# A change to a kernel

A Trainium2 kernel in raw Bass. Each change is traced through the code before it is run; then its result is given, and at the end why.

## The inputs

From the reference program:

~~~python
D_MODEL = 1024
BATCH = 1
SEQ = 2048
DEPTH = 1
DEC_BATCH = 8
DEC_SEQ = 4
PAST_LEN = 4096
PAGE_SIZE = 128
R_HEADS = 8
R_HEAD_DIM = 64
R_WIDTH = R_HEADS * R_HEAD_DIM
DECAY_RANK = 64
ICLR_RANK = 64
SHIFT_WIDTH = 3 * R_WIDTH + DECAY_RANK + ICLR_RANK
GN_EPS = 64e-5
A_HEADS = 8
A_KV_HEADS = 2
A_HEAD_DIM = 64
A_WIDTH = A_HEADS * A_HEAD_DIM
A_GROUP = A_HEADS // A_KV_HEADS
KV_WIDTH = A_KV_HEADS * A_HEAD_DIM
IDX_HEADS = 8
IDX_DIM = 32
TOPK_MAX = 256
Q_BLOCK = 128
PLE_DIM = 256
RMS_EPS = 1e-6
SPLITS = (SHIFT_WIDTH, R_WIDTH, A_WIDTH, KV_WIDTH, KV_WIDTH, IDX_HEADS * IDX_DIM, IDX_DIM, IDX_HEADS, A_WIDTH, D_MODEL, D_MODEL)
N_IN_COLS = SHIFT_WIDTH + R_WIDTH + 2 * A_WIDTH + 2 * KV_WIDTH + IDX_HEADS * IDX_DIM + IDX_DIM + IDX_HEADS + 2 * D_MODEL
kernel_name = "rwkv7_dsa_gated_hybrid_step"
_drawn_inputs = setup_inputs
def setup_inputs(seed: int = 0) -> dict:
    key = jax.random.key(seed)
    ks = jax.random.split(key, 32)
    f32 = jnp.float32
    nrm = lambda i, shape, scale: jax.random.normal(ks[i], shape, f32) * scale
    n_pages = PAST_LEN // PAGE_SIZE
    n_used = DEC_BATCH * n_pages
    n_phys = (n_used * 5) // 4
    perm = jax.random.permutation(ks[0], n_phys)
    page_table = perm[:n_used].reshape(DEC_BATCH, n_pages).astype(jnp.int32)
    return {
        'x_prompt': nrm(1, (BATCH, SEQ, D_MODEL), 1.0),
        'x_sample': nrm(2, (DEC_BATCH, DEC_SEQ, D_MODEL), 1.0),
        'p_prompt': nrm(3, (DEPTH, BATCH, SEQ, PLE_DIM), 1.0),
        'p_sample': nrm(4, (DEPTH, DEC_BATCH, DEC_SEQ, PLE_DIM), 1.0),
        'state_rwkv': nrm(5, (DEPTH, DEC_BATCH, R_HEADS, R_HEAD_DIM, R_HEAD_DIM), 0.5),
        'state_shift': nrm(6, (DEPTH, DEC_BATCH, SHIFT_WIDTH), 1.0),
        'cache_kv': nrm(7, (DEPTH, n_phys, PAGE_SIZE, 2, A_KV_HEADS, A_HEAD_DIM), 1.0),
        'cache_idx_k': nrm(8, (DEPTH, n_phys, PAGE_SIZE, IDX_DIM), 1.0),
        'page_table': page_table,
        'g_pre': 1.0 + nrm(9, (DEPTH, D_MODEL), 0.1),
        'w_in': nrm(10, (DEPTH, D_MODEL, N_IN_COLS), D_MODEL ** -0.5),
        'mu_shift': jax.random.uniform(ks[11], (DEPTH, SHIFT_WIDTH), f32),
        'w0': nrm(12, (DEPTH, R_WIDTH), 0.5),
        'w2': nrm(13, (DEPTH, DECAY_RANK, R_WIDTH), DECAY_RANK ** -0.5),
        'a0': nrm(14, (DEPTH, R_WIDTH), 0.1),
        'a2': nrm(15, (DEPTH, ICLR_RANK, R_WIDTH), ICLR_RANK ** -0.5),
        'k_k': 1.0 + nrm(16, (DEPTH, R_WIDTH), 0.1),
        'k_a': 1.0 + nrm(17, (DEPTH, R_WIDTH), 0.1),
        'r_k': nrm(18, (DEPTH, R_HEADS, R_HEAD_DIM), 0.1),
        'lnx_g': 1.0 + nrm(19, (DEPTH, R_WIDTH), 0.1),
        'lnx_b': nrm(20, (DEPTH, R_WIDTH), 0.01),
        'w_out_rwkv': nrm(21, (DEPTH, R_WIDTH, D_MODEL), R_WIDTH ** -0.5),
        'w_out_dsa': nrm(22, (DEPTH, A_WIDTH, D_MODEL), A_WIDTH ** -0.5),
        'w_out': nrm(23, (DEPTH, D_MODEL, D_MODEL), D_MODEL ** -0.5),
        'g_post': 1.0 + nrm(24, (DEPTH, D_MODEL), 0.1),
        'w_ple': nrm(25, (DEPTH, PLE_DIM, D_MODEL), PLE_DIM ** -0.5),
        'w_ple_gate': nrm(26, (DEPTH, D_MODEL, D_MODEL), D_MODEL ** -0.5),
    }
def setup_inputs(seed=0):
    import zlib
    import numpy as np
    out = dict(_drawn_inputs(seed))
    spreads = {}
    factors = {'k_k': 2.72, 'lnx_b': 8.0}
    for name, (base, spread) in spreads.items():
        noise = np.random.default_rng([zlib.crc32(name.encode()), seed]).standard_normal(out[name].shape)
        drawn = base * np.exp(spread * noise) if base else spread * noise
        out[name] = __import__('jax').numpy.asarray(drawn.astype(out[name].dtype))
    for name, factor in factors.items():
        out[name] = (out[name] * factor).astype(out[name].dtype)
    return out
~~~

## The kernel

This version passes the check below. Parts that the changes do not touch are left out, as marked.

~~~python
import concourse.bass as bass
import concourse.mybir as mybir
import numpy as np
from contextlib import ExitStack
F32 = mybir.dt.float32
BF16 = mybir.dt.bfloat16
I32 = mybir.dt.int32
U8 = mybir.dt.uint8
ALU = mybir.AluOpType
ACT = mybir.ActivationFunctionType
AX = mybir.AxisListType
D, T, PL = 1024, 2048, 256
SB, ST, PAST, PAGE = 8, 4, 4096, 128
NS = SB * ST
RH, HD, RW, SHIFT = 8, 64, 512, 1664
AH, KVH, G = 8, 2, 4
# ... lines 17 to 19 left out
P = 128
KD = D // P
NT = T // P
TG = T // 512
HT_W = T + NS
Z_SHIFT, Z_GR, Z_Q, Z_K, Z_V, Z_QI, Z_KW, Z_GA, Z_MR, Z_MA, NB = 0, 13, 17, 21, 22, 23, 25, 26, 30, 38, 46
# ... lines 26 to 46 left out
        self.eng, self.sem, self.n = eng, sem, 0
    def link(self, ins):
        self.n += 1
        ins.then_inc(self.sem, 1)
        self.eng.wait_ge(self.sem, self.n)
# ... lines 52 to 61 left out
class Stage:
# ... lines 63 to 72 left out
    def sb(self, name, shape, dt=F32):
        return self.ctx.enter_context(self.nc.sbuf_tensor(f"{self.name}_{name}", shape, dt))
    def ps(self, name, shape=(P, 512), dt=F32):
        return self.ctx.enter_context(self.nc.psum_tensor(f"{self.name}_{name}", list(shape), dt))
    def sem(self, name):
        self.used.append(self.nc.alloc_semaphore(f"{self.name}_{name}"))
        return self.used[-1]
    def sems(self, name, n):
        return [self.sem(f"{name}{i}") for i in range(n)]
    def block(self):
        return self.ctx.enter_context(self.nc.Block())
# ... lines 84 to 86 left out
        pt = s.ps("pt")
        loaded, zeroed, made, turned = s.sem("loaded"), s.sem("zeroed"), s.sem("made"), s.sem("turned")
        copied = s.sem("copied")
        block = s.block()
        @block.sync
        def _(sp):
            for name, (row, n) in PR.items():
                src = t[name].rearrange("l h d -> l (h d)") if name == "r_k" else t[name]
                sp.dma_start(rows[row:row + n, :], src.rearrange("l (k p) -> (l k) p", p=P)).then_inc(loaded, 16)
# ... lines 96 to 122 left out
        def _(pe):
            pe.wait_ge(loaded, 16 * len(PR))
            pe.wait_ge(made, 1)
            pe.transpose(pt[:, 0:NPAR], rows[:, :], k.ident[0:NPAR, 0:NPAR]).then_inc(turned, 1)
        @block.vector
        def _(dve):
            dve.wait_ge(turned, 1)
            dve.tensor_copy(k.param[:, :], pt[:, 0:NPAR]).then_inc(copied, 1)
            dve.wait_ge(copied, 1)
            r = PR["k_a"][0]
            dve.tensor_scalar(k.one_ka[:, :], k.param[:, r:r + 4], -1.0, 1.0, ALU.mult, ALU.add).then_inc(copied, 1)
# ... lines 134 to 142 left out
        scaled, turned, put = s.sems("scaled", 2), s.sems("turned", 2), s.sems("put", 2)
        block = s.block()
# ... lines 145 to 147 left out
        def _(sp):
            for n in range(NT):
                sp.dma_start(x[:, n, :], rows[n]).then_inc(x_in[n], 16)
            sp.dma_start(x[0:NS, NT, :], t["x_sample"].rearrange("b s d -> (b s) d")).then_inc(x_in[NT], 16)
# ... lines 152 to 171 left out
        def _(pe):
            def turn(i, it, m):
                pe.wait_ge(scaled[i], it + 1)
                pe.wait_ge(put[i], it * 2 + 1)
                for j in range(KD):
                    last = pe.transpose(tp[i][j // 4][:, (j % 4) * m:(j % 4 + 1) * m], xn[i][0:m, j * P:(j + 1) * P],
                                        k.ident[0:m, 0:m])
                last.then_inc(turned[i], 1)
            for i in range(2):
                pe.sem_inc(turned[i], 1)
            with pe.Fori(0, NT // 2) as it:
                for i in range(2):
                    turn(i, it, P)
            turn(0, NT // 2, NS)
# ... lines 186 to 202 left out
def stage_project(nc, t, k, h_t, z_t, z_s, name, runs, vector_work=None):
# ... lines 204 to 212 left out
        stored = s.sems("stored", TG)
        extra = vector_work(s) if vector_work else None
        block = s.block()
# ... lines 216 to 236 left out
        def _(sp):
            def load(u, j, col, width, n, load_n):
                sp.wait_ge(projected[TG], n + 1)
                sp.dma_start(w[u][:, :, 0:width], w_rows[:, :, bass.ds(col, width)]).then_inc(w_in[u], 16)
            each(sp, load)
# ... lines 242 to 279 left out
def stage_keys(nc, t, k, z_t, z_s, w_idx, w_idx_s):
    with Stage(nc, "key") as s:
# ... lines 282 to 286 left out
        z_in, turned, copied, stored = s.sems("z_in", 2), s.sems("turned", 2), s.sems("copied", 2), s.sems("stored", 2)
        packed, zeroed, finished = s.sem("packed"), s.sem("zeroed"), s.sem("finished")
        block = s.block()
        blocks = (Z_K, Z_V, Z_KW)
        kv = t["kv_prompt"].rearrange("l b s a h d -> (l b s) (a h d)")
# ... lines 292 to 308 left out
            def turn(src, i, m):
                for a, j in enumerate(blocks):
                    n = block_columns(j)[1]
                    last = pe.transpose(tp[i][0:m, a * P:a * P + n], src[0:n, a, 0:m], k.ident[0:n, 0:n])
                last.then_inc(turned[i], 1)
# ... lines 314 to 344 left out
        def _(act):
            def store(i, it, m, kv_rows, ik_rows):
                act.wait_ge(copied[i], it * 2 + 4)
                act.dma_start(kv_rows, tok[i][0:m, 0:2 * P]).then_inc(stored[i], 16)
                act.dma_start(ik_rows, tok[i][0:m, 2 * P:2 * P + ID]).then_inc(stored[i], 16)
# ... lines 350 to 356 left out
def score_base(g):
    return 4 * 512 * (g * (g + 1) // 2)
SCORE_W = score_base(TG)
def score_slice(b):
    g = b // 4
    return score_base(g) + (b % 4) * 512 * (g + 1)
def stage_index(nc, t, k, z_t, w_idx, scores):
    with Stage(nc, "idx") as s:
# ... lines 365 to 370 left out
        zeroed = s.sem("zeroed")
        block = s.block()
        qi_rows = z_t[Z_QI:Z_QI + 2].rearrange("j p c -> p j c")
        def slices(eng, body):
# ... lines 375 to 383 left out
        def _(sp):
            for r in range(4):
                sp.dma_start(ki[32 * r:32 * r + 32, :], z_t[Z_KW, 0:ID, 1:1 + T]).then_inc(ki_in, 16)
            sp.wait_ge(zeroed, 2)
            with sp.Fori(0, NT // 2) as it:
                for i in range(2):
                    sp.wait_ge(qi_free[i], it + 1)
                    for r in range(4):
                        row = slice(32 * r, 32 * r + 32)
                        sp.dma_start(qi[i][row, r::4, :], qi_rows[row, :, bass.ds(it * 256 + i * P + 1, P)])\
                          .then_inc(qi_in[i], 16)
        @block.gpsimd
        def _(pool):
            for i in range(2):
                pool.memset(qi[i][:, :, :], 0.0).then_inc(zeroed, 1)
        @block.tensor
        def _(pe):
# ... lines 401 to 403 left out
            def body(i, j, g, sl, n):
                for h in range(IH):
                    pe.wait_ge(relued[h], n + 1)
                    pe.matmul(dot[h][:, :], qi[i][:, h, :], ki[:, 512 * sl:512 * sl + 512],
                              start=True, stop=True).then_inc(dotted[h], 1)
# ... lines 409 to 420 left out
        def _(act):
            for h in range(IH):
                act.sem_inc(relued[h], 1)
            def body(i, j, g, sl, n):
                for h in range(IH):
                    act.wait_ge(dotted[h], n + 1)
                    act.wait_ge(summed[h], n + 1)
                    act.activation(rel[h][:, :], dot[h][:, :], ACT.Relu).then_inc(relued[h], 1)
            slices(act, body)
        @block.vector
        def _(dve):
            for h in range(IH):
                dve.sem_inc(summed[h], 1)
            def body(i, j, g, sl, n):
# ... lines 435 to 448 left out
def top_k_work(nc, k, scores, part):
    def prepare(s):
        thr, cand, sign, real = (s.sb(n, [P, NT], I32) for n in ("thr", "cand", "sign", "real"))
        bit, kept = s.sb("bit", [P, 1], I32), s.sb("kept", [P, NT], I32)
        count, need = s.sb("count", [P, NT]), s.sb("need", [P, NT])
# ... lines 454 to 457 left out
        first = TOPK // P
# ... lines 459 to 462 left out
        def run(block):
            @block.vector
            def _(dve):
# ... lines 466 to 494 left out
                for b in range(NT):
# ... lines 496 to 502 left out
                    th = realf[:, b:b + 1]
# ... lines 504 to 525 left out
                with dve.Fori(0, 32):
# ... lines 527 to 529 left out
                    chain.link(dve.tensor_reduce(s_total[:, :], s_quarter[:, :], AX.X, ALU.add))
# ... lines 531 to 537 left out
                chain.link(dve.tensor_reduce(s_total[:, :], s_quarter[:, :], AX.X, ALU.add))
                chain.link(dve.tensor_scalar(s_left[:, 0:1], s_total[:, :], -1.0, float(TOPK), ALU.mult, ALU.add))
# ... lines 540 to 542 left out
                for j, (at, _) in enumerate(QUARTERS):
                    chain.mark(dve.tensor_copy(s_need[at, :], s_left[:, j:j + 1]))
                chain.link(dve.tensor_scalar(tie[:, 0:LQ], part[:, :], s_realf, None, ALU.is_equal))
                chain.link(dve.tensor_tensor_scan(rank[:, 0:LQ], tie[:, 0:LQ], tie[:, 0:LQ], 0.0, ALU.add, ALU.max))
                chain.link(dve.scalar_tensor_tensor(tie[:, 0:LQ], rank[:, 0:LQ], s_need[:, :], tie[:, 0:LQ], ALU.is_le, ALU.mult))
                chain.link(dve.scalar_tensor_tensor(part[:, :], part[:, :], s_realf, tie[:, 0:LQ], ALU.is_gt, ALU.add))
# ... lines 549 to 749 stand in the diff
    def __init__(self, s, k, m, w2a2):
        self.k, self.m, self.w2a2 = k, m, w2a2
        self.E = [P, 4, m]
        (self.kk0, self.sq, self.kk, self.kka, self.lw, self.rate, self.mix, self.kx, self.bonus, self.norm) = (
# ... lines 754 to 763 left out
    def par(self, name, n=4):
        r = PR[name][0]
        return self.k.param[:, r:r + n, None].to_broadcast([P, n, self.m])
    def shift(self, dve, it, prev, cur):
# ... lines 768 to 798 left out
    def inverse_norm(self, dve, it):
        dve.wait_ge(self.f_sqrt, it + 1)
        dve.reciprocal(self.norm[:, :, :], self.norm[:, :, :]).then_inc(self.f_inv, 1)
# ... lines 802 to 854 left out
class GroupNorm:
    def __init__(self, s, k, m):
        self.k, self.m = k, m
        E = [P, 4, m]
        self.y, self.ysq, self.mean, self.gate, self.gth, self.bias = (
            s.sb("g_" + n, E) for n in ("y", "ysq", "mean", "gate", "gth", "bias"))
# ... lines 861 to 893 left out
    def inverse(self, dve, it):
# ... lines 895 to 898 left out
    def finish(self, eng, it, out):
# ... lines 900 to 910 left out
def stage_rwkv(nc, t, k, z_t, y_t):
    C = 32
    NC = P // C
    with Stage(nc, "rwk") as s:
# ... lines 915 to 917 left out
        zg = s.sb("zg", [P, 4, P])
        f = RwkvFeatures(s, k, P, w2a2)
        g = GroupNorm(s, k, P)
        E = [P, 4, P]
# ... lines 922 to 925 left out
        kt, bt = s.sb("kt", E), s.sb("bt", E)
# ... lines 927 to 938 left out
        y_out = s.sb("y_out", E)
        sem = {}
# ... lines 941 to 945 left out
        S = sem
        block = s.block()
        z_rows = z_t[0:13].rearrange("j p c -> p j c")
        g_rows = z_t[Z_GR:Z_GR + 4].rearrange("j p c -> p j c")
        y_rows = y_t[0].rearrange("j p c -> p j c")
# ... lines 951 to 1005 left out
            def turn(src, dst):
                for p in range(4):
                    last = pe.transpose(dst[:, p * P:(p + 1) * P], src[:, p, :], k.ident[:, :])
                last.then_inc(S["turned"], 1)
# ... lines 1010 to 1323 left out
        def sb(name, shape):
            return ctx.enter_context(nc.sbuf_tensor(name, shape, F32, side="right"))
# ... lines 1326 to 1344 left out
        sq, x2, th, y = s.sb("sq", [P, D], BF16), s.sb("x2", [P, D]), s.sb("th", [P, D]), s.sb("y", [P, D])
        ssq, rstd = s.sb("ssq", [P, 2]), s.sb("rstd", [P, 2])
        po = [s.ps(f"po{i}", [P, D]) for i in range(2)]
        pw, pg = s.ps("pw", [P, D]), s.ps("pg", [P, D])
        yr_in, x_in, p_in = (s.sem(n) for n in ("yr_in", "x_in", "p_in"))
        m_ld, m_th, branched, half, m_ok = (s.sems("m_ld", 2), s.sems("m_th", 2), s.sem("branched"), s.sem("half"),
                                            s.sem("m_ok"))
        part_ok, y_used, y_free = s.sem("part_ok"), s.sem("y_used"), s.sem("y_free")
        o_ok, sq_ok, rms_ok, inv_ok, n_ok, x2_ok, xt_ok, xt_c, p_ok, p_c, pw_ok, g_ok, th_ok, s_ok, out_ok, stored = (
            s.sem(n) for n in ("o_ok", "sq_ok", "rms_ok", "inv_ok", "n_ok", "x2_ok", "xt_ok", "xt_c", "p_ok", "p_c", "pw_ok",
                               "g_ok", "th_ok", "s_ok", "out_ok", "stored"))
        block = s.block()
        y_rows = y_t.rearrange("a j p c -> p (a j) c")
# ... lines 1358 to 1531 left out
def stage_rwkv_sample(nc, t, k, z_s, y_s, weights):
    with Stage(nc, "rws") as s:
# ... lines 1534 to 1538 left out
        before = s.sb("before", [SB, SHIFT])
        prev, cur = s.sb("prev", [P, 13, NS]), s.sb("cur", [P, 13, NS])
        zg = s.sb("zg", [P, 4, NS])
        last_t, shift = s.sb("last_t", [P, 13, SB]), before
# ... lines 1543 to 1552 left out
        ld, st_in, ready, shifted, shift_c, turned, tok_ok, sc_ok, q_in, stepped, yt_ok, y_in, yturn, outs = (
            s.sem(n) for n in ("ld", "st_in", "ready", "shifted", "shift_c", "turned", "tok_ok", "sc_ok", "q_in", "stepped",
                               "yt_ok", "y_in", "yturn", "outs"))
        fed, dec_ok, packed = s.sem("fed"), s.sem("dec_ok"), s.sem("packed")
        block = s.block()
# ... lines 1558 to 1589 left out
        E = [P, 32, HD]
# ... lines 1591 to 1593 left out
        def _(pool):
            for i in range(ST):
                pool.wait_ge(state_ok, i + 1)
                pool.tensor_tensor(fresh[:, :, :], st[:, :, :], keys(1, i), ALU.mult).then_inc(grown, 1)
                pool.tensor_tensor(vk[:, :, :], v32[:, i, :, None].to_broadcast(E), keys(2, i), ALU.mult).then_inc(grown, 1)
                pool.wait_ge(grown, 3 * i + 2)
                pool.tensor_tensor(fresh[:, :, :], fresh[:, :, :], vk[:, :, :], ALU.add).then_inc(grown, 1)
# ... lines 1601 to 1691 left out
def stage_sample_index(nc, t, k, z_s, w_idx_s, part):
    NPG = PAST // PAGE
# ... lines 1694 to 1704 left out
        wcol, sel = s.sb("wcol", [P, 2]), s.sb("sel", [P, 2, NS])
# ... lines 1706 to 1711 left out
        tab_in, pg_in, pg_free, wc_in, made, zeroed = (s.sem("tab_in"), s.sems("pg_in", 2), s.sems("pg_free", 2), s.sem("wc_in"),
                                                       s.sem("made"), s.sem("zeroed"))
        set_up, qb_ok, turned, copied, dotted, relued = (s.sem(n) for n in ("set_up", "qb_ok", "turned", "copied", "dotted",
                                                                            "relued"))
        new_ok, new_c, summed, added, step = (s.sem(n) for n in ("new_ok", "new_c", "summed", "added", "step"))
        pages_asked, pages_asked2, pg_in2 = s.sem("pages_asked"), s.sem("pages_asked2"), s.sems("pg_in2", 2)
        block = s.block()
# ... lines 1719 to 1849 left out
def stage_sample_bias(nc, t, k, part, bias_t):
    NPG = PAST // PAGE
    with Stage(nc, "sbi") as s:
        sc = s.sb("sc", [NS, L_S])
        turn = s.ps("turn", [P, 2048])
        step, joined, turned = s.sem("step"), s.sem("joined"), s.sem("turned")
        block = s.block()
        @block.tensor
        def _(pe):
            pe.wait_ge(joined, 1)
            for c in range(NPG + 1):
                n = P if c < NPG else ST
                last = pe.transpose(turn[0:n, c * NS:(c + 1) * NS], sc[:, c * P:c * P + n], k.ident[0:NS, 0:NS])
            last.then_inc(turned, 1)
        @block.vector
        def _(dve):
            chain = Chain(dve, step)
            for at, keys in QUARTERS:
                chain.mark(dve.tensor_copy(sc[:, keys], part[at, :]))
            chain.mark(dve.memset(bias_t[:, NPG, :], LOW))
            chain.catch_up()
            dve.sem_inc(joined, 1)
            dve.wait_ge(turned, 1)
            chain.mark(dve.tensor_copy(bias_t[:, 0:NPG, :], turn[:, 0:NPG * NS].rearrange("p (n c) -> p n c", c=NS)))
            chain.link(dve.tensor_copy(bias_t[0:ST, NPG, :], turn[0:ST, NPG * NS:(NPG + 1) * NS]))
def stage_sample_attend(nc, t, k, z_s, bias_t, y_s):
    NPG = PAST // PAGE
    NPH = t["cache_kv"].shape[1]
    NK = NPG + 1
    BUFS = 4
    with Stage(nc, "sat") as s:
        oc = nc.dram_tensor("sat_oc", [SB, NS, HD], F32).ap()
        table = s.sb("table", [1, SB * NPG], I32)
        kv = [s.sb(f"kv{i}", [P, NPG, 2 * P]) for i in range(BUFS)]
        kt = [s.sb(f"kt{i}", [P, NPG, P]) for i in range(2)]
        q_all, qb = s.sb("q_all", [P, SB, ST, KVH, G]), s.sb("qb", [P, NS])
        k_new, v_new = s.sb("k_new", [P, ST]), s.sb("v_new", [ST, SB, P])
        sm, pt = s.sb("sm", [P, NK, NS]), s.sb("pt", [P, NK, NS])
        mx, mrow, diag, top = s.sb("mx", [P, NS]), s.sb("mrow", [NS, 1]), s.sb("diag", [NS, NS]), s.sb("top", [P, NS])
# ... lines 1889 to 1891 left out
        row = s.sb("row", [NS, 1], I32)
        rowf = s.sb("rowf", [NS, 1])
        ya, zg, th, gate = s.sb("ya", [NS, RW]), s.sb("zg", [P, 4, NS]), s.sb("th", [P, 4, NS]), s.sb("gate", [P, 4, NS])
        ptr = s.ps("ptr", [P, 1024])
        ps = s.ps("ps", [P, 1536])
        pm, po, pd = s.ps("pm"), s.ps("po"), s.ps("pd")
        tab_in, kv_in, kv_free, vn_in, made = s.sem("tab_in"), s.sems("kv_in", BUFS), s.sems("kv_free", BUFS), s.sem("vn_in"), s.sem("made")
        kv_in2 = s.sems("kv_in2", BUFS)
        sem = {n: s.sem(n) for n in ("set_up", "step", "qb_ok", "turned", "copied", "scored", "masked", "mxd", "mx_t", "dg",
                                     "topp", "cent", "expd", "summed", "pvd", "dend", "o_ok", "stored", "ya_in", "yt", "thd",
                                     "pages", "pages2")}
        S = sem
        block = s.block()
# ... lines 1905 to 1938 left out
        def _(pe):
            pe.wait_ge(S["set_up"], 1)
            pe.wait_ge(vn_in, 16)
            with pe.Fori(0, SB // BUFS) as it:
                def turn(i):
                    b = it * BUFS + i
                    pe.wait_ge(kv_in[i], it * (8 * NPG) + 8 * NPG)
                    pe.wait_ge(kv_in2[i], it * (8 * NPG) + 8 * NPG)
                    for c in range(NPG // 4):
                        pe.wait_ge(S["copied"], b * (NPG // 4) + (c + 1))
                        o_ = 512 * (c % 2)
                        for a in range(4):
                            last = pe.transpose(ptr[:, o_ + a * P:o_ + (a + 1) * P], kv[i][:, 4 * c + a, 0:P], k.ident[:, :])
                        last.then_inc(S["turned"], 1)
# ... lines 1953 to 1981 left out
        def _(act):
            for sem_ in (S["copied"], S["copied"], S["expd"]):
                act.sem_inc(sem_, 1)
            with act.Fori(0, SB // BUFS) as it:
                for i in range(BUFS):
# ... lines 1987 to 1992 left out
                    for e in ([i - 1] if i else []) + ([i] if i == BUFS - 1 else []):
                        act.wait_ge(S["cent"], it * BUFS + (e + 1))
                        act.activation(pt[:, :, :], sm[:, :, :], ACT.Exp, scale=float(HD ** -0.5)).then_inc(S["expd"], 1)
            act.wait_ge(S["set_up"], 1)
            act.activation(th[:, :, :], zg[:, :, :], ACT.Tanh, scale=0.5).then_inc(S["thd"], 1)
        @block.vector
        def _(dve):
            for sem_ in (S["scored"], S["masked"], S["o_ok"]):
# ... lines 2001 to 2019 left out
            with dve.Fori(0, SB) as b:
# ... lines 2021 to 2024 left out
                dve.wait_ge(S["scored"], b + 2)
                bb = bias_t[:, :, bass.ds(b * ST, ST)]
                dve.wait_ge(S["expd"], b + 1)
                dve.tensor_tensor(sm[:, 0:NPG, :].rearrange("p n (t h) -> p n t h", t=ST),
                                  ps[:, 0:NPG * NS].rearrange("p (n t h) -> p n t h", n=NPG, t=ST),
                                  bb[:, 0:NPG, :, None].to_broadcast([P, NPG, ST, AH]), ALU.add).then_inc(S["masked"], 1)
                dve.tensor_tensor(sm[0:ST, NPG, :].rearrange("p (t h) -> p t h", t=ST),
                                  ps[0:ST, 1024:1024 + NS].rearrange("p (t h) -> p t h", t=ST),
                                  bb[0:ST, NPG, :, None].to_broadcast([ST, ST, AH]), ALU.add).then_inc(S["masked"], 1)
                dve.wait_ge(S["masked"], b * 2 + 3)
                dve.tensor_reduce(mx[:, :], sm[:, :, :].rearrange("p n c -> p c n"), AX.X, ALU.max).then_inc(S["mxd"], 1)
                dve.wait_ge(S["mx_t"], b + 1)
                chain.link(dve.tensor_reduce(mrow[:, :], pm[0:NS, 0:P], AX.X, ALU.max))
                dve.tensor_scalar(diag[:, :], k.ident[0:NS, 0:NS], mrow[:, 0:1], None, ALU.mult).then_inc(S["dg"], 1)
                dve.wait_ge(S["topp"], b + 1)
                chain.link(dve.tensor_copy(top[:, :], pm[:, 256:256 + NS]))
                dve.tensor_tensor(sm[:, :, :], sm[:, :, :], top[:, None, :].to_broadcast([P, NK, NS]), ALU.subtract)\
                   .then_inc(S["cent"], 1)
                dve.wait_ge(S["expd"], b + 2)
                dve.tensor_reduce(part[:, :], pt[:, :, :].rearrange("p n c -> p c n"), AX.X, ALU.add).then_inc(S["summed"], 1)
                dve.wait_ge(S["dend"], b + 1)
                chain.link(dve.reciprocal(inv[:, :], pd[0:NS, 0:1]))
                dve.wait_ge(S["pvd"], b + 1)
                dve.scalar_tensor_tensor(o_m[:, :], po[0:NS, 0:P], inv[:, :], own[:, :], ALU.mult, ALU.mult).then_inc(S["o_ok"], 1)
                dve.wait_ge(S["o_ok"], b * 4 + 2)
                dve.tensor_tensor(o[:, bass.ds(b, 1), :], o_m[:, None, 0:64], o_m[:, None, 64:128], ALU.add).then_inc(S["o_ok"], 1)
                chain.restart()
                dve.wait_ge(S["o_ok"], b * 4 + 3)
                dve.sem_inc(S["o_ok"], 2)
            dve.wait_ge(S["thd"], 1)
            chain.link(dve.scalar_tensor_tensor(gate[:, :, :], th[:, :, :], 1.0, zg[:, :, :], ALU.add, ALU.mult))
# ... lines 2056 to 2061 stand in the diff
    z_t = nc.dram_tensor("z_t", [NB, P, T + 1], F32).ap()
    y_t = nc.dram_tensor("y_t", [2, 4, P, T], F32).ap()
    with ExitStack() as ctx:
        k = Constants()
        def const(name, shape, dt=F32):
            return ctx.enter_context(nc.sbuf_tensor(name, shape, dt))
        k.ident, k.identb, k.heads = const("ident", [P, P]), const("identb", [P, P], BF16), const("heads", [P, P])
# ... lines 2069 to 2082 left out
        stage_project(nc, t, k, h_t, z_t, z_s, "pa", [(Z_K, 5, 1)])
        stage_keys(nc, t, k, z_t, z_s, w_idx, w_idx_s)
        stage_sample_index(nc, t, k, z_s, w_idx_s, part)
        scores = wide.enter_context(nc.sbuf_tensor("scores", [P, SCORE_W], F32))
        stage_index(nc, t, k, z_t, w_idx, scores)
        stage_project(nc, t, k, h_t, z_t, z_s, "pb", [(0, 3, 7), (Z_GA, 4, 5)], top_k_work(nc, k, scores, part))
        model.close()
        with nc.sbuf_tensor("bias_t", [P, PAST // PAGE + 1, NS], F32, side="right") as bias_t:
# ... lines 2091 to 2117 left out
        t[name] = nc.dram_tensor(f"out_{name}", shape, mb.dt.from_np(np.dtype("float32")), kind="ExternalOutput").ap()
# ... lines 2119 to 2121 left out
~~~

## The check

Each version is built for the chip and then run in the instruction-level simulator with its race detector on. The run must end, and the outputs must be finite and agree with the reference within bounds. A version can fail by a data race, a semaphore race, a deadlock, NaN or inf, wrong values, a read of memory that it has not written, or a refusal by the build. The simulator fills memory that was never written with NaN and refuses most reads of bytes that still belong to an earlier tile.

## Change 1, to the kernel above

~~~diff
--- before.py
+++ after.py
@@ -549,201 +549,6 @@
                 chain.link(dve.tensor_scalar(part[:, :], part[:, :], -1.0, -LOW, ALU.add, ALU.mult))
         return run
     return prepare
-def stage_attend(nc, t, k, z_t, scores, y_t):
-    with Stage(nc, "att") as s:
-        kt = s.sb("kt", [P, KVH, T])
-        v = s.sb("v", [P, NT, P])
-        qt = s.sb("qt", [P, AH, P])
-        zg = s.sb("zg", [P, 4, P])
-        th, gate, y = s.sb("th", [P, 4 * P]), s.sb("gate", [P, 4 * P]), s.sb("y", [P, AH * HD])
-        bias = s.sb("bias", [P, T])
-        seen = [s.sb(f"seen{i}", [P, T]) for i in range(2)]
-        prob = [s.sb(f"prob{i}", [P, T]) for i in range(2)]
-        prob_t = s.sb("prob_t", [P, 4, 512])
-        y_out = s.sb("y_out", [P, 4 * P])
-        top, shift = s.sb("top", [P, AH]), s.sb("shift", [P, AH])
-        total, inverse = s.sb("total", [P, AH]), s.sb("inverse", [P, AH])
-        ps = s.ps("ps", [P, T])
-        pt = [s.ps(f"pt{i}") for i in range(2)]
-        po = [s.ps(f"po{i}") for i in range(2)]
-        kv_in, q_in, zg_in = s.sem("kv_in"), s.sem("q_in"), s.sem("zg_in")
-        scored, s_read, topped, expd, p_used = (s.sem(n) for n in ("scored", "s_read", "topped", "expd", "p_used"))
-        turned, copied = s.sems("turned", 2), s.sems("copied", 2)
-        weighed = s.sem("weighed")
-        biased, inv_ok, y_ok, y_turned, y_done = (s.sem(n) for n in ("biased", "inv_ok", "y_ok", "y_turned", "y_done"))
-        tanhed, gated, stored, q_free = s.sem("tanhed"), s.sem("gated"), s.sem("stored"), s.sem("q_free")
-        may_read, y_free = s.sem("may_read"), s.sem("y_free")
-        zeroed, bias_free = s.sem("zeroed"), s.sem("bias_free")
-        block = s.block()
-        scale = float(HD ** -0.5)
-        q_rows = z_t[Z_Q:Z_Q + 4].rearrange("j p c -> p j c")
-        g_rows = z_t[Z_GA:Z_GA + 4].rearrange("j p c -> p j c")
-        y_rows = y_t[1].rearrange("j p c -> p j c")
-        def blocks(eng, body):
-            body(0, 0, 0, 0, True)
-            for g in range(TG):
-                with eng.Fori(0 if g else 1, 4) as j:
-                    body(j, g, j + 4 * g, j * (8 * (g + 1)) + 16 * g * (g + 1), False)
-        @block.sync
-        def _(sp):
-            for kv in range(KVH):
-                for half in range(2):
-                    sp.dma_start(kt[64 * half:64 * half + 64, kv, :], z_t[Z_K, 64 * kv:64 * kv + 64, 1:1 + T])\
-                      .then_inc(kv_in, 16)
-            sp.dma_start(v[:, :, :], t["kv_prompt"].rearrange("l b (n p) a h d -> p (l b n) a (h d)", p=P)[:, :, 1, :])\
-              .then_inc(kv_in, 16)
-            sp.wait_ge(zeroed, 1)
-            with sp.Fori(0, NT) as b:
-                sp.wait_ge(q_free, b + 1)
-                for half in range(2):
-                    row = slice(64 * half, 64 * half + 64)
-                    sp.dma_start(qt[row, half::2, :], q_rows[row, :, bass.ds(b * P + 1, P)]).then_inc(q_in, 16)
-                sp.wait_ge(y_done, b + 1)
-                sp.dma_start(zg[:, :, :], g_rows[:, :, bass.ds(b * P + 1, P)]).then_inc(zg_in, 16)
-        @block.tensor
-        def _(pe):
-            pe.sem_inc(q_free, 1)
-            for _ in range(2):
-                pe.sem_inc(p_used, 1)
-            for _ in range(4):
-                pe.sem_inc(weighed, 1)
-            pe.wait_ge(kv_in, 16 * (2 * KVH + 1))
-            def score(h, g, b):
-                pe.wait_ge(s_read, b * AH + (h + 1))
-                for sl in range(g + 1):
-                    last = pe.matmul(ps[:, 512 * sl:512 * sl + 512], qt[:, h, :], kt[:, h // G, 512 * sl:512 * sl + 512], start=True, stop=True)
-                last.then_inc(scored, 1)
-            def turn(h, c, g, b, u):
-                q = h * (g + 1) + c
-                if c == 0:
-                    pe.wait_ge(expd, b * AH + (h + 3))
-                pe.wait_ge(copied[q % 2], u + (q // 2 + 1))
-                for i in range(4):
-                    last = pe.transpose(pt[q % 2][:, P * i:P * i + P], prob[h % 2][:, 512 * c + P * i:512 * c + P * i + P],
-                                        k.ident[:, :])
-                last.then_inc(turned[q % 2], 1)
-                if c == g:
-                    pe.wait_ge(turned[q % 2], u + (q // 2 + 1))
-                    pe.sem_inc(p_used, 1)
-            def weigh(h, c, g, b, u):
-                q = h * (g + 1) + c
-                pe.wait_ge(copied[q % 2], u + (q // 2 + 2))
-                if c == 0 and h % 4 == 0:
-                    pe.wait_ge(y_done, b + 1)
-                for i in range(4):
-                    last = pe.matmul(po[h // 4][:, 64 * (h % 4):64 * (h % 4) + 64], prob_t[:, q % 4, P * i:P * i + P],
-                                     v[:, 4 * c + i, 64 * (h // G):64 * (h // G) + 64],
-                                     start=(c == 0 and i == 0), stop=(c == g and i == 3))
-                last.then_inc(weighed, 1)
-            def turn_output(b):
-                pe.wait_ge(y_ok, b * 2 + 2)
-                for i in range(4):
-                    last = pe.transpose(po[0][:, P * i:P * i + P], y[:, P * i:P * i + P], k.ident[:, :])
-                last.then_inc(y_turned, 1)
-            def body(j, g, b, u, first):
-                half = j * (4 * (g + 1)) + 8 * g * (g + 1)
-                pe.wait_ge(q_in, b * 32 + 32)
-                score(0, g, b)
-                if not first:
-                    turn_output(b - 1)
-                for h in range(AH):
-                    if h + 1 < AH:
-                        score(h + 1, g, b)
-                        if h + 1 == AH - 1:
-                            pe.wait_ge(scored, b * AH + AH)
-                            pe.sem_inc(q_free, 1)
-                    turn(h, 0, g, b, half)
-                    for c in range(g + 1):
-                        if c < g:
-                            turn(h, c + 1, g, b, half)
-                        weigh(h, c, g, b, half)
-            blocks(pe, body)
-            turn_output(NT - 1)
-        @block.scalar
-        def _(act):
-            for _ in range(2):
-                act.sem_inc(expd, 1)
-            for i in range(2):
-                act.sem_inc(copied[i], 1)
-            def exp(h, g, b):
-                n = 512 * (g + 1)
-                act.wait_ge(topped, b * AH + (h + 1))
-                act.wait_ge(p_used, b * AH + (h + 1))
-                act.activation(prob[h % 2][:, 0:n], seen[h % 2][:, 0:n], ACT.Exp, bias=shift[:, h:h + 1], scale=scale,
-                               accum_out=total[:, h:h + 1]).then_inc(expd, 1)
-            def body(j, g, b, u, first):
-                half = j * (4 * (g + 1)) + 8 * g * (g + 1)
-                act.wait_ge(inv_ok, b + 1)
-                exp(0, g, b)
-                act.wait_ge(zg_in, b * 16 + 16)
-                act.wait_ge(gated, b + 1)
-                act.activation(th[:, :], zg[:, :, :].rearrange("p a c -> p (a c)"), ACT.Tanh, scale=0.5)\
-                   .then_inc(tanhed, 1)
-                for h in range(AH):
-                    for c in range(g + 1):
-                        q = h * (g + 1) + c
-                        act.wait_ge(turned[q % 2], half + (q // 2 + 1))
-                        act.wait_ge(weighed, u + (q + 1))
-                        act.activation(prob_t[:, q % 4, :], pt[q % 2][:, :], ACT.Copy).then_inc(copied[q % 2], 1)
-                    if h + 1 < AH:
-                        exp(h + 1, g, b)
-            blocks(act, body)
-        @block.vector
-        def _(dve):
-            for sem in (s_read, inv_ok, y_done, gated):
-                dve.sem_inc(sem, 1)
-            dve.sem_inc(y_free, 1)
-            def finish(b):
-                dve.wait_ge(y_turned, b + 1)
-                dve.wait_ge(gated, b + 2)
-                dve.wait_ge(y_free, b + 1)
-                dve.scalar_tensor_tensor(y_out[:, :], po[0][:, :], 0.5, gate[:, :], ALU.mult, ALU.mult).then_inc(y_done, 1)
-            def body(j, g, b, u, first):
-                n = 512 * (g + 1)
-                for h in range(AH):
-                    dve.wait_ge(expd, b * AH + (h + 1))
-                    dve.wait_ge(scored, b * AH + (h + 1))
-                    if h == 0:
-                        dve.wait_ge(biased, b + 1)
-                    dve.sem_inc(may_read, 1)
-                    dve.tensor_tensor_reduce(seen[h % 2][:, 0:n], ps[:, 0:n], bias[:, 0:n], 1.0, -3.4e38, ALU.add, ALU.max,
-                                             accum_out=top[:, h:h + 1]).then_inc(s_read, 1)
-                    dve.wait_ge(s_read, b * AH + (h + 2))
-                    dve.tensor_scalar(shift[:, h:h + 1], top[:, h:h + 1], -scale, None, ALU.mult).then_inc(topped, 1)
-                    if h == 0 and not first:
-                        finish(b - 1)
-                    if h == 1:
-                        dve.wait_ge(tanhed, b + 1)
-                        dve.scalar_tensor_tensor(gate[:, :], th[:, :], 1.0, zg[:, :, :].rearrange("p a c -> p (a c)"),
-                                                 ALU.add, ALU.mult).then_inc(gated, 1)
-                dve.wait_ge(expd, b * AH + (AH + 2))
-                dve.reciprocal(inverse[:, :], total[:, :]).then_inc(inv_ok, 1)
-                dve.wait_ge(inv_ok, b + 2)
-                for i in range(2):
-                    dve.wait_ge(weighed, u + (4 * (g + 1) * (i + 1) + 4))
-                    dve.tensor_tensor(y[:, 256 * i:256 * i + 256].rearrange("p (h d) -> p h d", h=4),
-                                      po[i][:, 0:256].rearrange("p (h d) -> p h d", h=4),
-                                      inverse[:, 4 * i:4 * i + 4, None].to_broadcast([P, 4, HD]), ALU.mult).then_inc(y_ok, 1)
-            blocks(dve, body)
-            finish(NT - 1)
-        @block.gpsimd
-        def _(pool):
-            pool.memset(qt[:, :, :], 0.0).then_inc(zeroed, 1)
-            def store(b):
-                pool.wait_ge(y_done, b + 2)
-                pool.dma_start(y_rows[:, :, bass.ds(b * P, P)], y_out[:, :].rearrange("p (a c) -> p a c", a=4))\
-                    .then_inc(stored, 16)
-                pool.wait_ge(stored, b * 16 + 16)
-                pool.sem_inc(y_free, 1)
-            def body(j, g, b, u, first):
-                n = 512 * (g + 1)
-                pool.wait_ge(s_read, b * AH + 1)
-                pool.sem_inc(bias_free, 1)
-                pool.tensor_copy(bias[:, 0:n], scores[:, bass.ds(j * n + score_base(g), n)]).then_inc(biased, 1)
-                if not first:
-                    store(b - 1)
-            blocks(pool, body)
-            store(NT - 1)
 def decay_scale():
     return -float(np.exp(-0.5))
 class RwkvFeatures:
@@ -2056,6 +1861,257 @@
             dve.wait_ge(S["yt"], 1)
             chain.link(dve.scalar_tensor_tensor(y_s[1][:, :, :].rearrange("p a c -> p (a c)"), pd[:, 0:4 * NS], 0.5,
                                                 gate[:, :, :].rearrange("p a c -> p (a c)"), ALU.mult, ALU.mult))
+def attend_plan():
+    pairs = [(n // 4, n % 4) for n in range(4 * NT)]
+    slices = []
+    slice_no = {}
+    for n, (b, _) in enumerate(pairs):
+        for sl in range(b // 4 + 1):
+            slice_no[n, sl] = len(slices)
+            slices.append((n, sl, 512 if sl < b // 4 else P * (b % 4 + 1)))
+    units = []
+    first_unit, last_unit = {}, {}
+    for n, (b, hh) in enumerate(pairs):
+        mine = [("turn", n, u) for u in range((b + 2) // 2)]
+        if hh == 3:
+            mine.insert(1, ("flip", n, 0))
+            mine.insert(min(3, len(mine)), ("spread", n, 0))
+        first_unit[n] = len(units)
+        units += mine
+        last_unit[n] = len(units) - 1
+    by_vector = []
+    for kind, n, u in units:
+        nu = (pairs[n][0] + 2) // 2
+        by_vector.append(kind != "turn" or (n % 2 == 0 if nu == 1 else 5 * u < 2 * nu))
+    return pairs, slices, slice_no, units, first_unit, last_unit, by_vector
+def stage_attend(nc, t, k, z_t, scores, y_t):
+    with Stage(nc, "att") as s:
+        AHEAD = 2
+        pairs, slices, slice_no, units, first_unit, last_unit, by_vector = attend_plan()
+        NP = len(pairs)
+        copy_no = [sum(1 for w in by_vector[:i + 1] if w == by_vector[i]) for i in range(len(units))]
+        turn_no = [sum(1 for x in units[:i + 1] if x[0] == "turn") for i in range(len(units))]
+        kt = s.sb("kt", [P, T])
+        v = s.sb("v", [P, NT, P])
+        qt = [s.sb(f"qt{i}", [P, 4, P]) for i in range(2)]
+        zg = [s.sb(f"zg{i}", [P, 4, P]) for i in range(2)]
+        th, gate, gate2 = s.sb("th", [P, 4 * P]), s.sb("gate", [P, 4 * P]), s.sb("gate2", [P, 4 * P])
+        y_out = [s.sb(f"y_out{i}", [P, 4, P]) for i in range(2)]
+        seen = [[s.sb(f"seen{i}{e}", [P, T]) for e in range(2)] for i in range(3)]
+        prob_t = [s.sb(f"prob_t{i}", [P, 512]) for i in range(4)]
+        top = [s.sb(f"top{i}", [P, 2, TG]) for i in range(3)]
+        most = [s.sb(f"most{i}", [P, 2]) for i in range(3)]
+        shift = [s.sb(f"shift{i}", [P, 2]) for i in range(3)]
+        total = [s.sb(f"total{i}", [P, AH]) for i in range(2)]
+        inverse, inv_t = s.sb("inverse", [P, AH]), s.sb("inv_t", [AH, P])
+        sel = s.sb("sel", [AH, 4, P])
+        ps = [[s.ps(f"ps{i}{e}") for e in range(2)] for i in range(2)]
+        pt = [s.ps(f"pt{i}") for i in range(2)]
+        po = [s.ps(f"po{i}") for i in range(2)]
+        kv_in, q_in, zg_in = s.sem("kv_in"), s.sems("q_in", 2), s.sems("zg_in", 2)
+        scored, s_read, reduced, topped, expd = (s.sem(n) for n in ("scored", "s_read", "reduced", "topped", "expd"))
+        turned, weighed, copied_v, copied_a = (s.sem(n) for n in ("turned", "weighed", "copied_v", "copied_a"))
+        inv_ok, tanhed, gated, y_done, stored = s.sem("inv_ok"), s.sem("tanhed"), s.sem("gated"), s.sem("y_done"), s.sems("stored", 2)
+        sel_step, sel_ok = s.sem("sel_step"), s.sem("sel_ok")
+        block = s.block()
+        scale = float(HD ** -0.5)
+        q_rows = z_t[Z_Q:Z_Q + 4].rearrange("j (e d) c -> d (j e) c", e=2)
+        g_rows = z_t[Z_GA:Z_GA + 4].rearrange("j (e d) c -> d (j e) c", e=2)
+        y_rows = y_t[1].rearrange("j (e d) c -> d (j e) c", e=2)
+        def slices_at(n, pos):
+            if n + AHEAD >= NP:
+                return []
+            m = last_unit[n] - first_unit[n] + 1
+            count = pairs[n + AHEAD][0] // 4 + 1
+            return [sl for sl in range(count) if sl * m // count == pos]
+        def blocks_of(n, u):
+            b = pairs[n][0]
+            return [kb for kb in (2 * u, 2 * u + 1) if kb <= b]
+        @block.sync
+        def _(sp):
+            sp.dma_start(kt[:, :], z_t[Z_K, :, 1:1 + T]).then_inc(kv_in, 16)
+            sp.dma_start(v[:, :, :], t["kv_prompt"].rearrange("l b (n p) a h d -> p (l b n) a (h d)", p=P)[:, :, 1, :])\
+              .then_inc(kv_in, 16)
+            for b in range(NT):
+                cols = slice(b * P + 1, b * P + 1 + P)
+                if b >= 2:
+                    sp.wait_ge(scored, slice_no[4 * (b - 2) + 3, (b - 2) // 4] + 1)
+                for e in range(2):
+                    sp.dma_start(qt[b % 2][64 * e:64 * e + 64, :, :], q_rows[:, 4 * e:4 * e + 4, cols]).then_inc(q_in[b % 2], 16)
+                if b >= 2:
+                    sp.wait_ge(gated, b - 1)
+                for e in range(2):
+                    sp.dma_start(zg[b % 2][64 * e:64 * e + 64, :, :], g_rows[:, 4 * e:4 * e + 4, cols]).then_inc(zg_in[b % 2], 16)
+        @block.gpsimd
+        def _(pool):
+            chain = Chain(pool, sel_step)
+            chain.link(pool.memset(sel[:, :, :], 0.0))
+            view = sel[:, :, :].rearrange("p h (v d) -> p h v d", v=2)
+            pool.affine_select(out=view, in_=view, compare_op=ALU.not_equal, fill=1.0, base=0,
+                               pattern=[[-1, 4], [-4, 2], [0, 64]], channel_multiplier=1).then_inc(sel_ok, 1)
+            for b in range(NT):
+                cols = slice(b * P, b * P + P)
+                pool.wait_ge(y_done, b + 1)
+                for e in range(2):
+                    pool.dma_start(y_rows[:, 4 * e:4 * e + 4, cols], y_out[b % 2][64 * e:64 * e + 64, :, :]).then_inc(stored[b % 2], 16)
+            for i in range(2):
+                pool.wait_ge(stored[i], 32 * (NT // 2))
+        @block.tensor
+        def _(pe):
+            def score(n, sl):
+                b, hh = pairs[n]
+                z = slice_no[n, sl]
+                width = slices[z][2]
+                if sl == 0 and hh == 0:
+                    pe.wait_ge(q_in[b % 2], 32 * (b // 2) + 32)
+                if z >= 2:
+                    pe.wait_ge(s_read, 2 * (z - 1))
+                for e in range(2):
+                    w = slice(64 * e, 64 * e + 64)
+                    last = pe.matmul(ps[z % 2][e][:, 0:width], qt[b % 2][w, hh, :], kt[w, 512 * sl:512 * sl + width],
+                                     start=True, stop=True)
+                last.then_inc(scored, 1)
+            def copied(i):
+                pe.wait_ge(copied_v if by_vector[i] else copied_a, copy_no[i])
+            def turn(i):
+                _, n, u = units[i]
+                if u == 0:
+                    pe.wait_ge(expd, 2 * n + 2)
+                for e in range(2):
+                    for a, kb in enumerate(blocks_of(n, u)):
+                        last = pe.transpose(pt[i % 2][:, 256 * e + P * a:256 * e + P * a + P], seen[n % 3][e][:, P * kb:P * kb + P],
+                                            k.ident[:, :])
+                last.then_inc(turned, 1)
+            def flip(i):
+                _, n, _ = units[i]
+                pe.wait_ge(inv_ok, n // 4 + 1)
+                pe.transpose(pt[i % 2][0:AH, 0:P], inverse[:, :], k.ident[:, :]).then_inc(turned, 1)
+            def spread(i, flipped):
+                copied(flipped)
+                for hh in range(4):
+                    last = pe.matmul(pt[i % 2][:, P * hh:P * hh + P], sel[:, hh, :], inv_t[:, :], start=True, stop=True)
+                last.then_inc(turned, 1)
+            def weigh(i):
+                _, n, u = units[i]
+                b, hh = pairs[n]
+                copied(i)
+                if hh == 0 and u == 0 and b >= 2:
+                    pe.wait_ge(y_done, b - 1)
+                for a, kb in enumerate(blocks_of(n, u)):
+                    for e in range(2):
+                        last = pe.matmul(po[b % 2][64 * e:64 * e + 64, P * hh:P * hh + P], v[:, kb, 64 * e:64 * e + 64],
+                                         prob_t[i % 4][:, 256 * e + P * a:256 * e + P * a + P], start=(kb == 0), stop=(kb == b))
+                last.then_inc(weighed, 1)
+            pe.wait_ge(kv_in, 32)
+            pe.wait_ge(sel_ok, 1)
+            for n in range(AHEAD):
+                score(n, 0)
+            flipped = 0
+            for n in range(NP):
+                for i in range(first_unit[n], last_unit[n] + 1):
+                    kind = units[i][0]
+                    if i >= 2:
+                        copied(i - 2)
+                    if kind == "turn":
+                        turn(i)
+                    elif kind == "flip":
+                        flip(i)
+                        flipped = i
+                    else:
+                        spread(i, flipped)
+                    for sl in slices_at(n, i - first_unit[n]):
+                        score(n + AHEAD, sl)
+                    if i and units[i - 1][0] == "turn":
+                        weigh(i - 1)
+            weigh(len(units) - 1) if units[-1][0] == "turn" else None
+        def room_in_prob_t(eng, i):
+            if i >= 4 and units[i - 4][0] == "turn":
+                eng.wait_ge(weighed, turn_no[i - 4])
+        def halves(ap, i):
+            _, n, u = units[i]
+            return ap.rearrange("p (e c) -> p e c", e=2)[:, :, 0:P * len(blocks_of(n, u))]
+        @block.scalar
+        def _(act):
+            def exp(n):
+                b, hh = pairs[n]
+                act.wait_ge(topped, n + 1)
+                if hh == 0 and b >= 2:
+                    act.wait_ge(inv_ok, b - 1)
+                for e in range(2):
+                    row = seen[n % 3][e][:, 0:P * (b + 1)]
+                    act.activation(row, row, ACT.Exp, bias=shift[n % 3][:, e:e + 1], scale=scale,
+                                   accum_out=total[b % 2][:, 4 * e + hh:4 * e + hh + 1]).then_inc(expd, 1)
+            exp(0)
+            for n in range(NP):
+                b, hh = pairs[n]
+                if n + 1 < NP:
+                    exp(n + 1)
+                if hh == 0:
+                    act.wait_ge(zg_in[b % 2], 32 * (b // 2) + 32)
+                    if b:
+                        act.wait_ge(gated, b)
+                    act.activation(th[:, :], zg[b % 2][:, :, :].rearrange("p a c -> p (a c)"), ACT.Tanh, scale=0.5).then_inc(tanhed, 1)
+                for i in range(first_unit[n], last_unit[n] + 1):
+                    if not by_vector[i]:
+                        act.wait_ge(turned, i + 1)
+                        room_in_prob_t(act, i)
+                        act.activation(halves(prob_t[i % 4][:, :], i), halves(pt[i % 2][:, :], i), ACT.Copy).then_inc(copied_a, 1)
+        @block.vector
+        def _(dve):
+            def mask(n, sl):
+                b, _ = pairs[n]
+                z = slice_no[n, sl]
+                width = slices[z][2]
+                dve.wait_ge(scored, z + 1)
+                if sl == 0 and n >= 3:
+                    dve.wait_ge(turned, last_unit[n - 3] + 1)
+                c = score_slice(b) + 512 * sl
+                for e in range(2):
+                    dve.tensor_tensor_reduce(seen[n % 3][e][:, 512 * sl:512 * sl + width], ps[z % 2][e][:, 0:width],
+                                             scores[:, c:c + width], 1.0, -3.4e38, ALU.add, ALU.max,
+                                             accum_out=top[n % 3][:, e, sl:sl + 1]).then_inc(s_read, 1)
+                if sl < b // 4:
+                    return
+                dve.wait_ge(s_read, 2 * z + 2)
+                dve.tensor_reduce(most[n % 3][:, :], top[n % 3][:, :, 0:sl + 1], AX.X, ALU.max).then_inc(reduced, 1)
+                dve.wait_ge(reduced, n + 1)
+                dve.tensor_scalar(shift[n % 3][:, :], most[n % 3][:, :], -scale, None, ALU.mult).then_inc(topped, 1)
+            def finish(b):
+                dve.wait_ge(weighed, turn_no[last_unit[4 * b + 3]])
+                dve.wait_ge(copied_v, max(copy_no[i] for i in range(first_unit[4 * b + 3], last_unit[4 * b + 3] + 1)
+                                          if units[i][0] == "spread"))
+                if b >= 2:
+                    dve.wait_ge(stored[b % 2], 32 * (b // 2))
+                dve.scalar_tensor_tensor(y_out[b % 2][:, :, :].rearrange("p a c -> p (a c)"), po[b % 2][:, :], 0.5, gate2[:, :],
+                                         ALU.mult, ALU.mult).then_inc(y_done, 1)
+            for n in range(AHEAD):
+                mask(n, 0)
+            for n in range(NP):
+                b, hh = pairs[n]
+                if hh == 3:
+                    dve.wait_ge(expd, 2 * n + 2)
+                    dve.reciprocal(inverse[:, :], total[b % 2][:, :]).then_inc(inv_ok, 1)
+                if hh == 1:
+                    dve.wait_ge(tanhed, b + 1)
+                    dve.scalar_tensor_tensor(gate[:, :], th[:, :], 1.0, zg[b % 2][:, :, :].rearrange("p a c -> p (a c)"),
+                                             ALU.add, ALU.mult).then_inc(gated, 1)
+                for i in range(first_unit[n], last_unit[n] + 1):
+                    kind = units[i][0]
+                    if by_vector[i]:
+                        dve.wait_ge(turned, i + 1)
+                    if kind == "flip":
+                        dve.tensor_copy(inv_t[:, :], pt[i % 2][0:AH, 0:P]).then_inc(copied_v, 1)
+                    elif kind == "spread":
+                        dve.wait_ge(gated, b + 1)
+                        dve.tensor_tensor(gate2[:, :], pt[i % 2][:, :], gate[:, :], ALU.mult).then_inc(copied_v, 1)
+                    elif by_vector[i]:
+                        room_in_prob_t(dve, i)
+                        dve.tensor_copy(halves(prob_t[i % 4][:, :], i), halves(pt[i % 2][:, :], i)).then_inc(copied_v, 1)
+                    for sl in slices_at(n, i - first_unit[n]):
+                        mask(n + AHEAD, sl)
+                    if i == first_unit[n] and hh == 0 and b:
+                        finish(b - 1)
+            finish(NT - 1)
 class Constants:
     pass
 def build(nc, t):
~~~

### Trace

1. The hunks in order.
   - Hunk 1 deletes the old `stage_attend`, with every semaphore and wait it owned.
   - Hunk 2 adds `attend_plan`, a static list of pairs, slices and units.
   - It also adds a new `stage_attend`. Its SBUF is `kt`, `v`, two each of `qt`/`zg`/`y_out`/`total`, three `seen` pairs, three each of `top`/`most`/`shift`, four `prob_t`, `gate2`, `inverse`, `inv_t` and `sel`.
   - Its PSUM is `ps` (4 banks), `pt` (2) and `po` (2).
   - Its semaphores are all new names, without the initial `sem_inc` credits of the old stage.

2. Space. PSUM takes 4+2+2 = 8 banks, exactly the bank count the Trainium skill's PSUM page gives. In SBUF the new large tiles come to 92160 bytes, and the small ones (`sel` 2048, `inv_t` 512, the rest under 300) bring it to about 94900 per partition. The old stage held about 88200. The growth is under 7 KiB. `scores` is 81920 and `bias_t` 4224, for about 181000 named. The constants and other live tiles are in left-out lines, so the full total cannot be formed.

3. The plan by hand. For b=0, n=0,1,2 give one turn each (units 0,1,2). n=3 gives `["turn"]`, then flip at 1 and spread at min(3,2)=2, so units 3 turn, 4 flip, 5 spread. Block 1 is units 6..11. For b=2, hh=3 the order is T0,F,T1,S; for b=4 it is T0,F,T1,S,T2. In every case the flip precedes the spread. `sl * m // count == pos` is below m for every sl and nondecreasing in sl, so each slice of pair n+2 is handled once and in order. Pairs 0 and 1 have one slice, covered by `score(n, 0)` and `mask(n, 0)`.

4. Score operands. `kt[w]` and `qt[w, hh, :]` start at partition 64e on both sides, so K=64 in two row tiles. The PSUM page warns that different row tiles must not write one bank at once. Do e=0 and e=1 share a bank? They write `ps[z % 2][0]` and `ps[z % 2][1]`, separate banks. Kv head e occupies rows 64e of `z_t[Z_K]`, and `(j e)` indexing puts heads 4e..4e+3 in that half, matching `h//G` of the old code.

5. `ps` reuse. The tensor engine waits `s_read >= 2*(z-1)`, and each mask slice adds 2. At z=2 that is 2: slice 0 is read. At the last, z=159, it is 316: slices 0..157 are read. `scored >= z+1` precedes the mask's read. Widths sum to 512*(b//4)+128*(b%4+1) = 128(b+1), exactly the columns `exp` and `turn` use, and the truncated keys all lie after the query block.

6. Vector chain. `top` is read after `s_read >= 2z+2`, `most` after `reduced >= n+1`, and `shift` by the scalar engine after `topped >= n+1`. These waits meet the VectorE page's warning that DRAIN does not make a same-engine read-after-write safe. Inputs are one PSUM and one SBUF tensor, which is legal.

7. Can `seen[n%3]` be overwritten early? Pair 3 overwrites pair 0 after `turned >= last_unit[0]+1` = 1, by which time the transpose has read it. That transpose waited `expd >= 2n+2`, so `shift` and `top` of the same slot are free too. Does the wait cycle? In iteration n, `mask(n+2)` asks for the last unit of n-1, which the tensor engine issues before iteration n. It closes.

8. `pt` reuse. Before unit i, `copied(i - 2)` waits for that unit's copy on its own engine's counter. `copy_no` counts per engine in program order. At i=6 it waits unit 4, the flip, counted in `copied_v`. Different engines therefore touch a `pt` bank only in turn.

9. `prob_t` reuse. `room_in_prob_t` skips its wait when unit i-4 is not a turn. Is unit 8 (vector, slot 0) safe against the read of unit 0? Unit 4 is a flip, so no wait occurs there. Unit 6, also on vector, waited `weighed >= turn_no[2]` = 3, which covers unit 0. For unit 9 on scalar, unit 7 waited `weighed >= 4`. Generally, `turned >= i+1` comes from a transpose issued after `weigh(i-2)`, and the TensorE page says matmuls complete in program order. The gap closes.

10. `po` and has_written bits. Within a weigh, e=0 writes partitions 0-63 and e=1 64-127, so `start` for one never clears the other's quadrants. Does hh=1's `start` harm hh=0? It clears bits in the bank, but the hh=0 group has already ended and its data stays. For b>=2 the first weigh waits `y_done >= b-1`, so block b-2 has been evacuated.

11. Normalisation. The select keeps zero where p-h-4v != 0 and fills 1 elsewhere, so `sel[p,h,v*64+d]` is 1 at p=h+4v. The memset is linked first. The tensor engine waits `sel_ok`. The spread yields inverse of head 4v+hh on rows 64v, the same layout as `gate` and `po`. `total[:, 4e+hh]` uses the same index. `inverse` is transposed [128,8] to [8,128] with the full identity. Its rewrite in the next block follows the vector wait on the flip's `turned`. `inv_t` is rewritten only after the spread's `turned`.

12. `gate`/`gate2`/`th`/`total`. The spread waits `gated >= b+1`; finish waits the spread's `copied_v` count and all of block b's `weighed`. The scalar engine waits `gated >= b` before rewriting `th`, and `inv_ok >= b-1` before reusing `total[b%2]`. The formula po*0.5*inv*(th+1)*zg equals the old result.

13. DMA counts. `q_in[b%2]` and `zg_in[b%2]` add 32 per use, and waits are 32*(b//2)+32. The reload at b+2 comes only after `scored` or `gated` of block b, which follow those waits, so no other increment can satisfy them. `stored[b%2]` at b=2 requires 32, which is block 0's two stores; at the end 256 = 32*8. `kv_in` is waited at its full 32.

14. Deadlock trial at a block boundary, n=4b, position 0. The tensor engine needs copies already due, then `expd`, issued in scalar iteration 4b-1. It turns and scores, then does `weigh(i-1)`. The vector engine copies, masks, then `finish(b-1)` waits that weigh, whose copy lies in scalar iteration 4b-1. `exp(4b)` needs `topped` from vector iteration 4b-2, and nothing points back. For loads, `qt` of block 4 needs pair 11's last score, at iteration 9, and is used at iteration 14. The final `weigh` is issued after the loop, before `finish(NT-1)` can pass.

15. No fault found. The riskiest access is the rewrite of `seen[n % 3]`, closed by `dve.wait_ge(turned, last_unit[n - 3] + 1)`. The remaining doubt is the SBUF total with unseen live tiles, and unseen builder rules for the select. The forecast is a pass.

Verdict before the run: it passes the check (chance of passing: 84 in 100).

### Result

The version passed the check. It also gave the right result on a Trainium2 chip.

## Why change 1 passed

A near version failed with a data race:

~~~text
RaceCondition: Single-core race (core 0)
READ(att_gate2) without proper synchronization with prior op WRITE(att_gate2) which is DVE instruction #1868, but this READ is only synchronized with DVE instructions through #1866.
Prior Instruction I-10195 : DVE TensorTensor wait:S[att_gated]>=4 out=[dt.float32@att_gate2_set:[[512, 128], [1, 512]]] in=[dt.float32@att_pt1_set:[[512, 128], [1, 512]], dt.float32@att_gate_set:[[512, 128], [1, 512]]] op=AluOpType.mult  update:S[att_copied_v]++1
[cut]
~~~

From that version to this one:

~~~diff
--- before.py
+++ after.py
@@ -2079,4 +2079,6 @@
             def finish(b):
                 dve.wait_ge(weighed, turn_no[last_unit[4 * b + 3]])
+                dve.wait_ge(copied_v, max(copy_no[i] for i in range(first_unit[4 * b + 3], last_unit[4 * b + 3] + 1)
+                                          if units[i][0] == "spread"))
                 if b >= 2:
                     dve.wait_ge(stored[b % 2], 32 * (b // 2))
~~~

The place where it could most easily have broken is `gate2`. The vector engine writes it in the spread unit (`dve.tensor_tensor(gate2[:, :], ...)`, incrementing `copied_v`). It reads it in `finish(b)`, called in the first unit of the next block or, for the last block, after the loop.

The line that keeps it right is `dve.wait_ge(copied_v, max(copy_no[i] ... if units[i][0] == "spread"))`. The near version differs only by lacking it. Its message names the write: the DVE TensorTensor into `att_gate2`, waiting `att_gated>=4`, hence b=3. The unordered READ, synchronized only through #1866, is likely the `scalar_tensor_tensor` in `finish(3)`. `weighed` does not cover that write here: block 3 ends in the spread, and the weigh of its last turn was issued before the tensor engine waited for the spread's copy.

Earlier blocks were likely protected by chance. For b up to 2, the one-slice `mask` just before `finish` runs `dve.wait_ge(s_read, 2 * z + 2)` after the spread. At n=16, `mask(18, 0)` returns at `if sl < b // 4`, so no such wait remains.

The rule is the VectorE page's: the DRAIN does not make a same-engine read-after-write safe, and a semaphore is one remedy. The message enforces the same. Whether the near version reads stale bytes on a chip was not run.

The trace in hindsight. The forecast was right. Step 12 decided it, briefly: "finish waits the spread's `copied_v` count". It did not rank that line as the riskiest; step 15 named the `seen` rewrite instead.

Step 1 is false in "Its semaphores are all new names": only `reduced`, `copied_v`, `copied_a`, `sel_step` and `sel_ok` are new; fourteen, such as `scored`, `s_read` and `expd`, keep their old names. Its SBUF list also leaves out `th` and `gate`, which the 92160 of step 2 does count. In step 14, "then does `weigh(i-1)`" holds only from b=5 on: blocks 0 to 3 end in the spread, so the weigh of their last turn was issued earlier. Nothing later rested on these.

The other numbers recount correctly, among them 92160 bytes, 160 slices and `stored` at 256. The pass settles the two open doubts of step 15: the space total, which rested on left-out lines, and the builder's acceptance of `affine_select`.

To carry over. When a stage defers a vector instruction that reads what an earlier vector instruction wrote, find a wait that covers the write, such as one on the writer's own semaphore or a later vector instruction's, or an explicit drain, at every trip; a wait that sits before the read only for small block numbers does not cover the rest.
